# Two-layer trunk: dilated attention, gated spatial MLP, squared-ReLU feed-forward

A Trainium2 kernel in Tile, and a series of changes to it. Each change is traced through the code, then its result is given.

Weights stream as [128, 1024] subs: a DMA on the sync queue fills `raw`, ScalarE copies it to `hi` in F32R, and VectorE writes the remainder to `lo`, from where TensorE multiplies both against the split activations in `hs` or a `half` tile. A list `steps` holds one entry per sub and per mark, and the step loop emits each step's matmuls, then its `after` callback, its hooks and the deferred work. Deferred work sits in `queue` (attention and layer norm, emitted under `BUDGET`) and in `due` (the gelu and gate stages), both keyed by the step count `now[0]`. PSUM holds two two-bank `acc` tiles and four one-bank `aux` tiles; most SBUF tags of pool `tp` have one or two slots. `tc.manual_schedule()` keeps the written order, and Tile adds the semaphores and hands a slot on once every accessor of its earlier tile is done.

## The reference

~~~python
import math
import jax, jax.numpy as jnp
from jax import lax
import numpy as np
D_MODEL = 2048
BATCH = 1
SEQ = 256
DEPTH = 2
HEAD_DIM = 128
MIX_WIDTH = D_MODEL
ATTN_HEADS = (MIX_WIDTH // 2) // HEAD_DIM
ATTN_WIDTH = ATTN_HEADS * HEAD_DIM
GMLP_WIDTH = MIX_WIDTH - ATTN_WIDTH
GMLP_GROUPS = 8
GMLP_GROUP_DIM = GMLP_WIDTH // GMLP_GROUPS
CHUNK = 128
DILATED_BRANCHES = ((128, 1), (512, 4), (2048, 16))
ROPE_THETA = 10000.0
D_FF = 4 * D_MODEL
NORM_EPS = 1e-6
LN_EPS = 1e-5
IN_WIDTH = 3 * ATTN_WIDTH + 2 * GMLP_WIDTH
kernel_name = "hybrid_dilated_attn_gmlp_trunk"
def rms_norm(x, g):
    xf = x.astype(jnp.float32)
    y = xf * lax.rsqrt(jnp.mean(xf * xf, axis=-1, keepdims=True) + NORM_EPS)
    return (y * g.astype(jnp.float32)).astype(x.dtype)
def layer_norm(x, g, b):
    xf = x.astype(jnp.float32)
    mu = jnp.mean(xf, axis=-1, keepdims=True)
    xc = xf - mu
    var = jnp.mean(xc * xc, axis=-1, keepdims=True)
    y = xc * lax.rsqrt(var + LN_EPS) * g.astype(jnp.float32) + b.astype(jnp.float32)
    return y.astype(x.dtype)
def rotary(x, pos):
    half = HEAD_DIM // 2
    inv_freq = ROPE_THETA ** (-jnp.arange(half, dtype=jnp.float32) / half)
    ang = pos.astype(jnp.float32)[:, None] * inv_freq[None, :]
    cos = jnp.cos(ang)[None, :, None, :]
    sin = jnp.sin(ang)[None, :, None, :]
    xf = x.astype(jnp.float32)
    x1, x2 = xf[..., :half], xf[..., half:]
    return jnp.concatenate([x1 * cos - x2 * sin, x2 * cos + x1 * sin], axis=-1).astype(x.dtype)
def dilated_branch(q, k, v, window, dilation):
    B, S, H, Dh = q.shape
    blk = window // dilation
    span = dilation * blk
    s_pad = -(-S // span) * span
    nb = s_pad // span
    pad = ((0, 0), (0, s_pad - S), (0, 0), (0, 0))
    def blocks(t):
        return jnp.pad(t, pad).reshape(B, nb, blk, dilation, H, Dh)
    def with_prev(t):
        prev = jnp.concatenate([jnp.zeros_like(t[:, :1]), t[:, :-1]], axis=1)
        return jnp.concatenate([prev, t], axis=2)
    qb = blocks(q)
    kc = with_prev(blocks(k))
    vc = with_prev(blocks(v))
    scores = jnp.einsum('bnqrhd,bnkrhd->bnrhqk', qb, kc,
                        preferred_element_type=jnp.float32) * (Dh ** -0.5)
    qi = jnp.arange(blk)[:, None]
    kj = jnp.arange(2 * blk)[None, :]
    dist = qi - kj + blk
    key_idx = jnp.arange(nb)[:, None, None] * blk - blk + kj[None]
    valid = (dist >= 0)[None] & (dist <= blk)[None] & (key_idx >= 0)
    scores = jnp.where(valid[None, :, None, None], scores, -jnp.inf)
    m = jnp.max(scores, axis=-1, keepdims=True)
    p = jnp.exp(scores - m)
    l = jnp.sum(p, axis=-1, keepdims=True)
    o = jnp.einsum('bnrhqk,bnkrhd->bnqrhd', p / l, vc.astype(jnp.float32))
    lse = jnp.transpose((m + jnp.log(l))[..., 0], (0, 1, 4, 2, 3))
    o = o.reshape(B, s_pad, H, Dh)[:, :S]
    lse = lse.reshape(B, s_pad, H)[:, :S]
    return o, lse
def dilated_attention(q, k, v):
    outs, lses = [], []
    for window, dilation in DILATED_BRANCHES:
        o, lse = dilated_branch(q, k, v, window, dilation)
        outs.append(o)
        lses.append(lse)
    w = jax.nn.softmax(jnp.stack(lses, axis=0), axis=0)
    return jnp.einsum('nbsh,nbshd->bshd', w, jnp.stack(outs, axis=0))
def chunked_gmlp(u, v, ln_g, ln_b, w_s, b_s):
    B, S, _ = u.shape
    nc = S // CHUNK
    v = layer_norm(v.reshape(B, S, GMLP_GROUPS, GMLP_GROUP_DIM), ln_g, ln_b)
    v = v.reshape(B, nc, CHUNK, GMLP_GROUPS, GMLP_GROUP_DIM)
    causal = jnp.tril(jnp.ones((CHUNK, CHUNK), dtype=w_s.dtype))
    sp = jnp.einsum('gts,bcsgd->bctgd', w_s * causal[None], v) \
        + jnp.transpose(b_s)[None, None, :, :, None]
    out = u.reshape(B, nc, CHUNK, GMLP_GROUPS, GMLP_GROUP_DIM) * sp
    return out.reshape(B, S, GMLP_WIDTH)
def setup_inputs(seed: int = 0) -> dict:
    key = jax.random.key(seed)
    ks = jax.random.split(key, 13)
    f32 = jnp.float32
    nrm = lambda k, shape, s: jax.random.normal(k, shape, f32) * s
    return {
        "x": nrm(ks[0], (BATCH, SEQ, D_MODEL), 1.0),
        "norm1_g": 1.0 + nrm(ks[1], (DEPTH, D_MODEL), 0.02),
        "w_in": nrm(ks[2], (DEPTH, D_MODEL, IN_WIDTH), D_MODEL ** -0.5),
        "gmlp_ln_g": 1.0 + nrm(ks[3], (DEPTH, GMLP_GROUPS, GMLP_GROUP_DIM), 0.02),
        "gmlp_ln_b": nrm(ks[4], (DEPTH, GMLP_GROUPS, GMLP_GROUP_DIM), 0.02),
        "w_spatial": nrm(ks[5], (DEPTH, GMLP_GROUPS, CHUNK, CHUNK), CHUNK ** -0.5),
        "b_spatial": 1.0 + nrm(ks[6], (DEPTH, GMLP_GROUPS, CHUNK), 0.1),
        "w_out": nrm(ks[7], (DEPTH, MIX_WIDTH, D_MODEL), MIX_WIDTH ** -0.5),
        "norm2_g": 1.0 + nrm(ks[8], (DEPTH, D_MODEL), 0.02),
        "w_up": nrm(ks[9], (DEPTH, D_MODEL, D_FF), D_MODEL ** -0.5),
        "w_down": nrm(ks[10], (DEPTH, D_FF, D_MODEL), D_FF ** -0.5),
        "final_g": 1.0 + nrm(ks[11], (D_MODEL,), 0.02),
    }
def reference(x, norm1_g, w_in, gmlp_ln_g, gmlp_ln_b, w_spatial, b_spatial,
              w_out, norm2_g, w_up, w_down, final_g):
    B, S, _ = x.shape
    pos = jnp.arange(S, dtype=jnp.int32)
    splits = [ATTN_WIDTH, 2 * ATTN_WIDTH, 3 * ATTN_WIDTH, 3 * ATTN_WIDTH + GMLP_WIDTH]
    for l in range(DEPTH):
        h = rms_norm(x, norm1_g[l])
        z = h @ w_in[l]
        q, k, v, gu, gv = jnp.split(z, splits, axis=-1)
        heads = (B, S, ATTN_HEADS, HEAD_DIM)
        q = rotary(q.reshape(heads), pos)
        k = rotary(k.reshape(heads), pos)
        attn = dilated_attention(q, k, v.reshape(heads)).reshape(B, S, ATTN_WIDTH)
        gm = chunked_gmlp(jax.nn.gelu(gu), jax.nn.gelu(gv), gmlp_ln_g[l], gmlp_ln_b[l],
                          w_spatial[l], b_spatial[l])
        mix = jnp.concatenate([attn.astype(x.dtype), gm.astype(x.dtype)], axis=-1)
        x = x + mix @ w_out[l]
        h2 = rms_norm(x, norm2_g[l])
        x = x + jnp.square(jax.nn.relu(h2 @ w_up[l])) @ w_down[l]
    return rms_norm(x, final_g)
_drawn_inputs = setup_inputs
def setup_inputs(seed=0):
    import zlib
    import numpy as np
    out = dict(_drawn_inputs(seed))
    spreads = {}
    factors = {'norm1_g': 3.218, 'gmlp_ln_g': 7.991, 'gmlp_ln_b': 8.0, 'final_g': 8.41, 'norm2_g': 8.0}
    for name, (base, spread) in spreads.items():
        noise = np.random.default_rng([zlib.crc32(name.encode()), seed]).standard_normal(out[name].shape)
        drawn = base * np.exp(spread * noise) if base else spread * noise
        out[name] = __import__('jax').numpy.asarray(drawn.astype(out[name].dtype))
    for name, factor in factors.items():
        out[name] = (out[name] * factor).astype(out[name].dtype)
    return out
~~~

## The kernel

This version passes the check below.

~~~python
import math
from contextlib import ExitStack
import concourse.bass as bass
import concourse.tile as tile
from concourse import mybir
from concourse._compat import with_exitstack
F32 = mybir.dt.float32
F32R = mybir.dt.float32r
I32 = mybir.dt.int32
AF = mybir.ActivationFunctionType
OP = mybir.AluOpType
AX = mybir.AxisListType
P = 128
D = 2048
S = 256
DEPTH = 2
KC = D // P
NH = 8
AW = NH * P
INW = 5 * AW
DFF = 4 * D
NORM_EPS = 1e-6
LN_EPS = 1e-5
SCALE = P ** -0.5
GC0 = math.sqrt(2.0 / math.pi)
GC1 = GC0 * 0.044715
MAGIC = float(0x5F3759DF)
BRANCHES = ((128, 1), (512, 4), (2048, 16))
NEG = -1.0e30
RAW_BUFS = 4
SUB_BUFS = 7
AHEAD = 5
BUDGET = 1.2
def constants():
    import numpy as np
    half = P // 2
    inv = (10000.0 ** (-np.arange(half, dtype=np.float64) / half)).astype(np.float32)
    ang = (np.arange(S, dtype=np.float32)[:, None] * inv[None, :]).astype(np.float64)
    cos, sin = np.cos(ang).T, np.sin(ang).T
    cos = np.concatenate([cos, cos], 0)
    sin = np.concatenate([-sin, sin], 0)
    d = P + np.arange(P)[:, None] - np.arange(2 * P)[None, :]
    n = np.zeros(d.shape)
    for window, dilation in BRANCHES:
        n += (d >= 0) & (d <= window) & (d % dilation == 0)
    mask = np.where(n > 0, np.log(np.maximum(n, 1)), NEG)
    tri = np.triu(np.ones((P, P)))
    return np.concatenate([cos, sin, mask, tri, np.eye(P)], 1).astype(np.float32)
@with_exitstack
def trunk(ctx: ExitStack, tc: tile.TileContext, layout, xT, consts, gains, w, b_sp, w_sp, out):
    nc = tc.nc
    ctx.enter_context(tc.manual_schedule())
    cp = ctx.enter_context(tc.tile_pool(name="cp", bufs=1))
    wp = ctx.enter_context(tc.tile_pool(name="wp", bufs=1))
    tp = ctx.enter_context(tc.tile_pool(name="tp", bufs=1))
    pacc = ctx.enter_context(tc.tile_pool(name="pacc", bufs=2, space=bass.MemoryType.PSUM))
    paux = ctx.enter_context(tc.tile_pool(name="paux", bufs=4, space=bass.MemoryType.PSUM))
    vec, act, pe = nc.vector, nc.scalar, nc.tensor
    def t32(name, shape, bufs=1, tag=None):
        return tp.tile([P, *shape], F32, name=name, tag=tag or name, bufs=bufs)
    def acc_banks():
        return pacc.tile([P, 2, 512], F32, name="acc", tag="acc")
    def aux_bank():
        return paux.tile([P, 512], F32, name="aux", tag="aux")
    class Sub:
        def __init__(self, *spec):
            self.i = len(layout)
            self.kc, self.n = spec[-2:]
            layout.append(spec)
        def load(self, parts):
            self.raw = wp.tile([P, 1024], F32, name="raw", tag="raw", bufs=RAW_BUFS)
            m = 1024 // parts
            for j in range(parts):
                nc.sync.dma_start(self.raw[:, j * m:(j + 1) * m], w[self.i][:, j * m:(j + 1) * m])
        def split(self, parts):
            hi = wp.tile([P, 1024], F32R, name="hi", tag="hi", bufs=SUB_BUFS)
            lo = wp.tile([P, 1024], F32R, name="lo", tag="lo", bufs=SUB_BUFS)
            m = 1024 // parts
            for j in range(parts):
                r = slice(j * m, (j + 1) * m)
                act.activation(hi[:, r], self.raw[:, r], AF.Copy)
                vec.tensor_tensor(lo[:, r], self.raw[:, r], hi[:, r].bitcast(F32), op=OP.subtract)
            self.hi = hi.rearrange("p (k n) -> p k n", n=self.n)
            self.lo = lo.rearrange("p (k n) -> p k n", n=self.n)
    con = cp.tile([P, 1024], F32, name="con")
    cols = cp.tile([P, (2 * DEPTH + 1) * KC + 2 * DEPTH * NH], F32, name="cols")
    g_all = cols[:, 0:(2 * DEPTH + 1) * KC].rearrange("p (a b) -> p a b", b=KC)
    lnb = cols[:, (2 * DEPTH + 1) * KC:].rearrange("p (a b c) -> p a b c", a=DEPTH, b=2)
    cos, sin = con[:, 0:256], con[:, 256:512]
    mask, tri, ident = con[:, 512:768], con[:, 768:896], con[:, 896:1024]
    ones = cp.tile([P, P], F32, name="ones")
    x = cp.tile([P, KC, S], F32, name="x")
    hs = cp.tile([P, KC, 2, S], F32R, name="hs")
    queue, due = [], []
    now = [0]
    def later(delay, cost, fn):
        queue.append((now[0] + delay, cost, fn))
    def soon(delay, fn):
        due.append((now[0] + delay, fn))
    def run_queue(budget):
        for item in [i for i in due if i[0] <= now[0]]:
            due.remove(item)
            item[1]()
        while queue and queue[0][0] <= now[0] and budget > 0:
            _, cost, fn = queue.pop(0)
            budget -= cost
            fn()
    def run_until(done):
        while not done():
            queue.pop(0)[2]()
    def flush():
        while due:
            due.pop(0)[1]()
        run_until(lambda: not queue)
    class Norm:
        def __init__(self, g):
            self.g = g
            self.acc = []
        def chunks(self, c, n=2):
            for j in range(c, c + n):
                act.activation(hs[:, j, 0, :], x[:, j, :], AF.Copy, scale=g_all[:, self.g, j:j + 1])
                vec.scalar_tensor_tensor(hs[:, j, 1, :], x[:, j, :], g_all[:, self.g, j:j + 1],
                                         hs[:, j, 0, :].bitcast(F32), op0=OP.mult, op1=OP.subtract)
        def square(self, c, alone=False):
            sq = t32("nsq", [2, S], tag="cross", bufs=2) if self.acc else t32("nacc", [2, S])
            act.activation(sq, x[:, c:c + 2, :], AF.Square)
            if not self.acc or alone:
                self.acc.append(sq)
            else:
                vec.tensor_tensor(self.acc[0], self.acc[0], sq, op=OP.add)
        def factor(self):
            ps = aux_bank()
            for tt in range(2):
                n = 0
                for a in self.acc:
                    for j in range(2):
                        n += 1
                        pe.matmul(ps[:, tt:tt + 1], lhsT=a[:, j, tt * P:(tt + 1) * P], rhs=ones[:, 0:1],
                                  start=(tt == 0 and n == 1), stop=(n == 2 * len(self.acc)), skip_group_check=True)
            self.r = t32("nr", [2])
            rsqrt(vec, self.r, ps[:, 0:2], 1.0 / D, NORM_EPS, [2])
            self.diag = t32("ndiag", [2, P])
            for tt in range(2):
                vec.tensor_scalar(self.diag[:, tt, :], ident, self.r[:, tt:tt + 1], None, op0=OP.mult)
        def spread(self, copy=True):
            self.ps = aux_bank()
            pe.matmul(self.ps[:, 0:S], lhsT=ones, rhs=self.diag.rearrange("p a b -> p (a b)"), start=True, stop=True)
            if not copy:
                return
            self.R = t32("nR", [S])
            act.activation(self.R, self.ps[:, 0:S], AF.Copy)
    def rsqrt(e, y, src, scale, eps, shape):
        tag = "x".join(map(str, shape))
        v = t32("rv", shape, tag=f"rv{tag}")
        t = t32("rt", shape, tag=f"rt{tag}")
        vec.tensor_scalar(v, src, scale, eps, op0=OP.mult, op1=OP.add)
        vec.tensor_scalar(t.bitcast(I32), v.bitcast(I32), 1, None, op0=OP.logical_shift_right)
        e.tensor_scalar(y.bitcast(I32), t.bitcast(I32), -1.0, MAGIC, op0=OP.mult, op1=OP.add)
        for _ in range(3):
            e.tensor_tensor(t, y, y, op=OP.mult)
            e.tensor_tensor(t, t, v, op=OP.mult)
            e.tensor_scalar(t, t, -0.5, 1.5, op0=OP.mult, op1=OP.add)
            e.tensor_tensor(y, y, t, op=OP.mult)
    steps = []
    def transposed(name, l, row0, nk, col0, ncols, moving, after, between=None):
        order = [(c, k) for c in range(0, ncols, 256) for k in range(0, nk, 4)]
        if between:
            h = nk // 8
            order[h:2 * h], order[2 * h:3 * h] = order[2 * h:3 * h], order[h:2 * h]
        accs = {}
        for n, (c, k0) in enumerate(order):
            if between and n == nk // 4:
                mark(between)
            wt = Sub(name, l, row0 + k0 * P, col0 + c, 4, 256)
            def mm(wt=wt, k0=k0, c=c):
                if k0 == 0:
                    accs[c] = acc_banks()
                for cb in range(2):
                    ps = accs[c][:, cb, :]
                    for k in range(4):
                        xs = moving(k0 + k)
                        pe.matmul(ps, lhsT=wt.hi[:, k, cb * P:(cb + 1) * P], rhs=xs.rearrange("p a b -> p (a b)"),
                                  start=(k0 + k == 0), stop=False, skip_group_check=True)
                        pe.matmul(ps[:, S:], lhsT=wt.lo[:, k, cb * P:(cb + 1) * P], rhs=xs[:, 0, :],
                                  start=False, stop=(k0 + k == nk - 1), skip_group_check=True)
            steps.append((wt, mm, (lambda c=c: after(c, accs[c])) if k0 + 4 == nk else None))
    def natural(name, l, col0, ncols, after):
        for c in range(0, ncols, 512):
            acc = [None]
            for k0 in range(0, KC, 2):
                wt = Sub(name, l, k0 * P, col0 + c, 2, 512)
                def mm(wt=wt, k0=k0, acc=acc):
                    if k0 == 0:
                        acc[0] = acc_banks()
                    for k in range(2):
                        for tt in range(2):
                            xh = hs[:, k0 + k, 0, tt * P:(tt + 1) * P]
                            xl = hs[:, k0 + k, 1, tt * P:(tt + 1) * P]
                            hi, lo = wt.hi[:, k, :], wt.lo[:, k, :]
                            ps = acc[0][:, tt, :]
                            pe.matmul(ps, lhsT=xh, rhs=hi, start=(k0 + k == 0), stop=False)
                            pe.matmul(ps, lhsT=xh, rhs=lo, start=False, stop=False)
                            pe.matmul(ps, lhsT=xl, rhs=hi, start=False, stop=(k0 + k == KC - 1))
                steps.append((wt, mm, (lambda c=c, acc=acc: after(c, acc[0])) if k0 + 2 == KC else None))
    def mark(fn):
        steps.append((None, fn, None))
    def from_hs(k):
        return hs[:, k, :, :]
    def from_tiles(tiles, n):
        return lambda k: tiles[k // n][0][:, k % n, :, :]
    def new_half(cell):
        cell[0] = tp.tile([P, NH, 2, S], F32R, name="half", tag="half", bufs=2)
    def gelu(z, u, then):
        act.activation(u, z, AF.Square)
        def inner():
            vec.scalar_tensor_tensor(u, u, GC0 / (4 * GC1), z, op0=OP.add, op1=OP.mult)
            act.activation(u, u, AF.Tanh, scale=8 * GC1)
            soon(1, outer)
        def outer():
            then(u, z)
        soon(1, inner)
    def joined(z, ps, scale=1.0):
        cross = t32("cross", [2, S], bufs=2)
        act.activation(cross, ps[:, :, S:], AF.Copy, scale=scale)
        if scale == 1.0:
            vec.tensor_tensor(z, cross, ps[:, :, 0:S], op=OP.add)
        else:
            vec.scalar_tensor_tensor(z, ps[:, :, 0:S], scale, cross, op0=OP.mult, op1=OP.add)
    def update(norm, c, ps, final, last):
        vec.tensor_tensor(x[:, c:c + 2, :], x[:, c:c + 2, :], ps[:, :, 0:S], op=OP.add)
        vec.tensor_tensor(x[:, c:c + 2, :], x[:, c:c + 2, :], ps[:, :, S:], op=OP.add)
        if final:
            if not last:
                norm.chunks(c)
            norm.square(c, last and c == KC - 2)
    def layer(l, n1, n2, n3, last):
        par = {}
        def start():
            sb = t32("spb", [NH, P])
            nc.scalar.dma_start(sb, bass.AP(tensor=b_sp.tensor, offset=b_sp.offset + l * AW,
                                            ap=[[0, P], [P, NH], [1, P]]))
            ws = tp.tile([P, NH, P], F32, name="wsp", tag="wsp", bufs=1)
            nc.scalar.dma_start(ws, w_sp[l])
            par["spb"], par["wsp"] = sb, ws
            nc.gpsimd.tensor_tensor(ws, ws, tri[:, None, :].to_broadcast([P, NH, P]), op=OP.mult)
            par["vt"] = t32("vt", [2, AW])
            par["heads"] = par["normed"] = 0
        def shift():
            for i in range(2):
                ps = aux_bank()
                pe.matmul(ps, lhsT=ones, rhs=par["wsp"][:, 4 * i:4 * i + 4, :].rearrange("p a b -> p (a b)"),
                          start=True, stop=True)
                for g in range(4 * i, 4 * i + 4):
                    sb = par["spb"][:, g, :]
                    vec.scalar_tensor_tensor(sb, ps[:, (g - 4 * i) * P:(g - 4 * i + 1) * P], lnb[:, l, 1, g:g + 1], sb,
                                             op0=OP.mult, op1=OP.add)
        mark(start)
        mix_a, mix_g = [None], [None]
        qk = {}
        def after_v(c, ps):
            for tt in range(2):
                act.activation(par["vt"][:, tt, c:c + 512], ps[:, tt, :], AF.Copy, scale=n1.r[:, tt:tt + 1])
        def rope():
            n1.spread()
            n1.cos, n1.sin = t32("cosR", [S]), t32("sinR", [S])
            vec.tensor_tensor(n1.cos, cos, n1.ps[:, 0:S], op=OP.mult)
            vec.tensor_tensor(n1.sin, sin, n1.ps[:, 0:S], op=OP.mult)
            n1.half = t32("nhalf", [2])
            vec.tensor_scalar(n1.half, n1.r, 0.5, None, op0=OP.mult)
        def after_qk(name, j, ps):
            o = t32(name, [2, S], bufs=2)
            joined(o, ps)
            sw = t32("sw", [2, S], bufs=1, tag="tmpA")
            h = P // 2
            act.activation(sw[0:h], o[h:P], AF.Copy)
            act.activation(sw[h:P], o[0:h], AF.Copy)
            vec.tensor_tensor(o, o, n1.cos[:, None, :].to_broadcast([P, 2, S]), op=OP.mult)
            vec.tensor_tensor(sw, sw, n1.sin[:, None, :].to_broadcast([P, 2, S]), op=OP.mult)
            vec.tensor_tensor(o, o, sw, op=OP.add)
            qk[name] = o
            if name == "q":
                q, k = qk["q"], qk["k"]
                later(2, 3.0, lambda: scores(j, q, k))
        def scores(j, q, k):
            s1, s0 = aux_bank(), aux_bank()
            for h in range(2):
                pe.matmul(s1[:, h * S:(h + 1) * S], lhsT=q[:, h, P:S], rhs=k[:, h, :], start=(h == 0), stop=True,
                          skip_group_check=True)
            for h in range(2):
                pe.matmul(s0[:, h * P:(h + 1) * P], lhsT=q[:, h, 0:P], rhs=k[:, h, 0:P], start=(h == 0), stop=True,
                          skip_group_check=True)
            p1, p0 = t32("p1", [2, S], bufs=1), t32("p0", [2, P], bufs=1)
            m = t32("mx", [2, 2])
            den = t32("den", [2, 2])
            for n, (s, p, w) in enumerate(((s1, p1, S), (s0, p0, P))):
                vec.scalar_tensor_tensor(p, s[:, 0:2 * w].rearrange("p (a b) -> p a b", a=2), SCALE,
                                         mask[:, None, 2 * P - w:].to_broadcast([P, 2, w]), op0=OP.mult, op1=OP.add)
                vec.tensor_reduce(m[:, n, :], p, axis=AX.X, op=OP.max, negate=True)
                for h in range(2):
                    act.activation(p[:, h, :], p[:, h, :], AF.Exp, bias=m[:, n, h:h + 1],
                                   accum_out=den[:, n, h:h + 1])
            later(1, 1.5, lambda: normalise(j, p1, p0, den))
        def normalise(j, p1, p0, den):
            vec.reciprocal(den, den)
            for n, p in enumerate((p1, p0)):
                for h in range(2):
                    act.activation(p[:, h, :], p[:, h, :], AF.Copy, scale=den[:, n, h:h + 1])
            later(1, 0.5, lambda: turn(j, p1, p0))
        def turn(j, p1, p0):
            pts = []
            for h in range(2):
                ps = aux_bank()
                for n, src in enumerate((p0[:, h, :], p1[:, h, 0:P], p1[:, h, P:S])):
                    pe.transpose(ps[:, n * P:(n + 1) * P], src, ident)
                pt = t32("pt", [3 * P], bufs=2)
                act.activation(pt, ps[:, 0:3 * P], AF.Copy)
                pts.append(pt)
            later(1, 1.0, lambda: values(j, pts))
        def values(j, pts):
            ps = aux_bank()
            vt = par["vt"]
            for h in range(2):
                c = (2 * j + h) * P
                pe.matmul(ps[:, h * S:(h + 1) * S], lhsT=vt[:, 0, c:c + P], rhs=pts[h][:, 0:S], start=(h == 0),
                          stop=False, skip_group_check=True)
                pe.matmul(ps[:, h * S + P:(h + 1) * S], lhsT=vt[:, 1, c:c + P], rhs=pts[h][:, S:3 * P], start=False,
                          stop=True, skip_group_check=True)
            if mix_a[0] is None:
                new_half(mix_a)
            to_half(mix_a[0], 2 * j, ps.rearrange("p (a b) -> p a b", a=2))
            par["heads"] += 1
        def to_half(t, c, src):
            act.activation(t[:, c:c + 2, 0, :], src, AF.Copy)
            vec.tensor_tensor(t[:, c:c + 2, 1, :], src, t[:, c:c + 2, 0, :].bitcast(F32), op=OP.subtract)
        def after_gv(c, ps):
            z, u = t32("gz", [2, 512], tag="tmpB"), t32("gu", [2, 512], tag="tmpA")
            for tt in range(2):
                act.activation(z[:, tt, :], ps[:, tt, :], AF.Copy, scale=n1.half[:, tt:tt + 1])
            def then(u, z):
                run_until(lambda: par["heads"] == 4)
                if c == 0:
                    par["y"] = t32("gy", [2, AW], tag="vt")
                    par["mv"] = t32("mv", [2, NH, 2])
                vec.scalar_tensor_tensor(par["y"][:, :, c:c + 512], u, 1.0, z, op0=OP.add, op1=OP.mult)
                later(1, 1.5, lambda: stats(c // P))
            gelu(z, u, then)
        def stats(g0):
            y, mv = par["y"], par["mv"]
            st = t32("bst", [2, 4, 6])
            for tt in range(2):
                for g in range(4):
                    vec.bn_stats(st[:, tt, g, :], y[:, tt, (g0 + g) * P:(g0 + g + 1) * P])
            for tt in range(2):
                for g in range(4):
                    vec.bn_aggr(mv[:, tt, g0 + g, :], st[:, tt, g, :])
            later(0, 1.0, lambda: layer_norm(g0))
        def layer_norm(g0):
            y, mv = par["y"], par["mv"]
            r = t32("lr", [2, 4])
            rsqrt(nc.gpsimd, r, mv[:, :, g0:g0 + 4, 1], 1.0, LN_EPS, [2, 4])
            for g in range(4):
                for tt in range(2):
                    yg = y[:, tt, (g0 + g) * P:(g0 + g + 1) * P]
                    nc.gpsimd.tensor_scalar(yg, yg, mv[:, tt, g0 + g, 0:1], r[:, tt, g:g + 1],
                                            op0=OP.subtract, op1=OP.mult)
            par["normed"] += 4
        def spatial(g0):
            run_until(lambda: par["normed"] > g0)
            ps = aux_bank()
            for h in range(2):
                for c in range(2):
                    pe.matmul(ps[:, (2 * h + c) * P:(2 * h + c + 1) * P],
                              lhsT=par["y"][:, c, (g0 + h) * P:(g0 + h + 1) * P],
                              rhs=par["wsp"][:, g0 + h, :], start=(h == 0 and c == 0), stop=True, skip_group_check=True)
            return ps
        def after_gu(c, ps):
            z, u = t32("uz", [2, S], tag="tmpB"), t32("ug", [2, S], tag="tmpA")
            joined(z, ps, 0.5)
            vec.tensor_tensor(z, z, n1.R[:, None, :].to_broadcast([P, 2, S]), op=OP.mult)
            def then(u, z):
                ps = spatial(c // P)
                vec.scalar_tensor_tensor(u, u, 1.0, z, op0=OP.add, op1=OP.mult)
                soon(1, lambda: gate(c // P, u, ps))
            gelu(z, u, then)
        def gate(g0, u, ps):
            sp = t32("sp", [2, S], tag="cross", bufs=2)
            for h in range(2):
                g = g0 + h
                vec.scalar_tensor_tensor(sp[:, h, :].rearrange("p (a b) -> p a b", a=2),
                                         ps[:, h * S:(h + 1) * S].rearrange("p (a b) -> p a b", a=2),
                                         lnb[:, l, 0, g:g + 1],
                                         par["spb"][:, g, None, :].to_broadcast([P, 2, P]),
                                         op0=OP.mult, op1=OP.add)
            vec.tensor_tensor(u, u, sp, op=OP.mult)
            if mix_g[0] is None:
                new_half(mix_g)
            to_half(mix_g[0], g0, u)
        base = len(steps)
        natural("w_in", l, 2 * AW, AW, after_v)
        if l == 0:
            for i in range(KC // 4):
                hook(base + 2 + i, lambda i=i: (n1.square(4 * i), n1.square(4 * i + 2)))
        hook(base + 6, n1.factor)
        hook(base + 8, rope)
        hook(base + 10, shift)
        for j in range(4):
            transposed("w_in", l, 0, KC, AW + j * 256, 256, from_hs, lambda c, ps, j=j: after_qk("k", j, ps))
            transposed("w_in", l, 0, KC, j * 256, 256, from_hs, lambda c, ps, j=j: after_qk("q", j, ps))
        natural("w_in", l, 4 * AW, AW, after_gv)
        transposed("w_in", l, 0, KC, 3 * AW, AW, from_hs, after_gu)
        both = from_tiles([mix_a, mix_g], NH)
        transposed("w_out", l, 0, KC, 0, D, both, lambda c, ps: update(n2, c // P, ps, True, False), between=flush)
        hid = [[None] for _ in range(8)]
        def after_up(e):
            def f(c, ps):
                if hid[e][0] is None:
                    new_half(hid[e])
                z = t32("mz", [2, S], tag="tmpA")
                joined(z, ps)
                vec.tensor_tensor(z, z, n2.R[:, None, :].to_broadcast([P, 2, S]), op=OP.mult)
                vec.scalar_tensor_tensor(z, z, 0.0, z, op0=OP.max, op1=OP.mult)
                to_half(hid[e][0], c // P, z)
            return f
        base = len(steps)
        for e in range(9):
            if e < 8:
                transposed("w_up", l, 0, KC, e * 1024, 1024, from_hs, after_up(e))
            if e:
                transposed("w_down", l, (e - 1) * 1024, 8, 0, D, from_tiles([hid[e - 1]], NH),
                           lambda c, ps, e=e: update(n3, c // P, ps, e == 8, last))
        hook(base + 1, n2.factor)
        hook(base + 2, n2.spread)
    hooks = {}
    def hook(i, fn):
        hooks.setdefault(i, []).append(fn)
    norms = [Norm(i) for i in range(2 * DEPTH + 1)]
    for l in range(DEPTH):
        layer(l, norms[2 * l], norms[2 * l + 1], norms[2 * l + 2], l == DEPTH - 1)
    subs = [wt for wt, _, _ in steps if wt is not None]
    loaded, split = [0], [0]
    def load_to(n, parts=1):
        while loaded[0] < min(n, len(subs)):
            subs[loaded[0]].load(parts)
            loaded[0] += 1
    def split_to(n, parts=1):
        while split[0] < min(n, len(subs)):
            subs[split[0]].split(parts)
            split[0] += 1
            load_to(split[0] + RAW_BUFS)
    xv = xT.rearrange("(k p) t -> p k t", p=P)
    def load_x(c, n):
        nc.sync.dma_start(x[:, c:c + n, :], xv[:, c:c + n, :])
    nc.scalar.dma_start(cols, gains)
    load_x(0, 2)
    load_to(1, 2)
    for c in range(2, 8, 2):
        load_x(c, 2)
        load_to(1 + c // 2)
    nc.scalar.dma_start(con, consts)
    vec.memset(ones, 1.0)
    for c in range(0, KC, 2):
        norms[0].chunks(c, 2)
        if c < 4:
            split_to(c // 2 + 1, 2)
        elif c < 10:
            split_to(c // 2 + 1)
        if 2 <= c < 10:
            load_x(c + 6, 2)
    done = 0
    for n, (wt, mm, after) in enumerate(steps):
        now[0] = done
        if wt is None:
            mm()
        else:
            split_to(done + 1 + AHEAD)
            mm()
            done += 1
            if after is not None:
                after()
        for fn in hooks.get(n, []):
            fn()
        run_queue(BUDGET)
    flush()
    n = norms[-1]
    n.factor()
    n.spread(copy=False)
    ov = out.rearrange("(k p) t -> p k t", p=P)
    for c in range(KC):
        vec.scalar_tensor_tensor(x[:, c, :], x[:, c, :], g_all[:, n.g, c:c + 1], n.ps[:, 0:S], op0=OP.mult, op1=OP.mult)
        if c % 2:
            nc.sync.dma_start(ov[:, c - 1:c + 1, :], x[:, c - 1:c + 1, :])
def kernel(x, norm1_g, w_in, gmlp_ln_g, gmlp_ln_b, w_spatial, b_spatial, w_out, norm2_g, w_up, w_down, final_g):
    import numpy as np
    import concourse.bacc as bacc
    from concourse.bass_utils import run_bass_kernel_spmd
    a = {k: np.asarray(v) for k, v in locals().items() if k not in ("np", "bacc", "run_bass_kernel_spmd")}
    gains = np.stack([v for l in range(DEPTH) for v in (a["norm1_g"][l], a["norm2_g"][l])] + [a["final_g"]])
    norm = np.stack([a["gmlp_ln_g"], a["gmlp_ln_b"]], 1)
    arrays = {
        "xT": a["x"][0].T,
        "consts": constants(),
        "gains": np.concatenate([gains.reshape(-1, P).T, norm.reshape(-1, P).T], 1),
        "b_sp": a["b_spatial"],
        "w_sp": a["w_spatial"].transpose(0, 3, 1, 2),
    }
    arrays = {f"in_{k}": np.ascontiguousarray(v) for k, v in arrays.items()}
    nc = bacc.Bacc("TRN2", target_bir_lowering=False, num_devices=1)
    def dram(k, shape, kind="ExternalInput"):
        return nc.dram_tensor(k, shape, F32, kind=kind).ap()
    ap = {k: dram(k, v.shape) for k, v in arrays.items()}
    count = sum(a[k].size for k in ("w_in", "w_out", "w_up", "w_down")) // (P * 1024)
    layout = []
    with tile.TileContext(nc) as tc:
        trunk(tc, layout, ap["in_xT"], ap["in_consts"], ap["in_gains"], dram("in_w", (count, P, 1024)),
              ap["in_b_sp"], ap["in_w_sp"], dram("out", (D, S), "ExternalOutput"))
    w = np.empty((count, P, 1024), np.float32)
    for i, (k, l, r0, c0, kc, n) in enumerate(layout):
        w[i].reshape(P, kc, n)[:] = a[k][l, r0:r0 + kc * P, c0:c0 + n].reshape(kc, P, n).transpose(1, 0, 2)
    arrays["in_w"] = w
    r = run_bass_kernel_spmd(nc, [arrays], core_ids=[0])
    return np.ascontiguousarray(r.results[0]["out"].T)[None]
~~~

## The check

Each version is built for the chip and then run in the instruction-level simulator with its race detector on. The run must end, and the outputs must be finite and agree with the reference within bounds. A version can fail by a data race (a PSUM bank conflict among them), a semaphore race, a deadlock, NaN or inf, wrong values, a read of memory that it has not written, or a refusal by the build. The simulator fills memory that was never written with NaN and refuses most reads of bytes that still belong to an earlier tile. Tile gives a tile its slot at its first write; tiles of one tag take their slots in the order in which the code first writes them, while other ready work may be reordered; a deadlock over slots is found when the kernel is built.

## Change 1, to the kernel above

~~~diff
--- before.py
+++ after.py
@@ -268,7 +268,7 @@
             n1.half = t32("nhalf", [2])
             vec.tensor_scalar(n1.half, n1.r, 0.5, None, op0=OP.mult)
         def after_qk(name, j, ps):
-            o = t32(name, [2, S], bufs=2)
+            o = t32(name, [2, S], bufs=2 if name == "k" else 1)
             joined(o, ps)
             sw = t32("sw", [2, S], bufs=1, tag="tmpA")
             h = P // 2
~~~

The change gives the tag "q" in after_qk one slot in place of two, while "k" keeps two. Two things are to be checked: whether scores for one head pair is emitted, with its last read of q, before joined first writes the next pair's q, and whether the q and k captured by the deferred lambda are still that pair's live tiles when scores runs.

In layer 0, pair `j` takes its `q` subs at steps 20+8j to 23+8j, so `after_qk` for "q" runs with `now[0]` = 23+8j and `later(2, 3.0, ...)` sets `scores` for 25+8j. The pair before ran `scores`, `normalise`, `turn` and `values` at 17, 18, 19 and 20+8j, so `scores` heads the queue and `BUDGET` lets it out at 25+8j. Its four matmuls, with `lhsT=q[:, h, P:S]` and `lhsT=q[:, h, 0:P]`, are the last reads of that `q`. `joined` writes the next `q` at 31+8j, six steps later, when every accessor of the one slot is already emitted. Layer 1 has the same distances, and `flush` in "w_out" hands it an empty queue.

`q, k = qk["q"], qk["k"]` binds locals, and the lambda captures these and the parameter `j`. The write to `qk["k"]` at 27+8j leaves them alone. That next `k` takes the other of two slots; pair `j`'s own `k` slot is first rewritten at 35+8j. At 25+8j both captured tiles are live.

Verdict: it passes the check.

Result: the version passed the check.

## Change 2, to the kernel above

~~~diff
--- before.py
+++ after.py
@@ -258,6 +258,11 @@
         mix_a, mix_g = [None], [None]
         qk = {}
         def after_v(c, ps):
+            if l == 0 and c == 0:
+                soon(5, lambda: values_in(c, ps))
+            else:
+                values_in(c, ps)
+        def values_in(c, ps):
             for tt in range(2):
                 act.activation(par["vt"][:, tt, c:c + 512], ps[:, tt, :], AF.Copy, scale=n1.r[:, tt:tt + 1])
         def rope():
~~~

The change postpones layer 0's first evacuation of values from PSUM into vt by five steps, through soon and a new values_in. Two things are to be checked: whether values_in reads the first acc tile before the third acc tile is first written in that slot, and whether n1.r and both column halves of vt are written before their readers are emitted.

`natural` gives each 512-column half eight subs, so the first `acc` tile is written in steps 0 to 7 and the second in steps 8 to 15, each in its own slot of two banks. `after_v` for `c` = 0 runs with `now[0]` = 7 and `soon(5, ...)` makes the entry due at 12. `run_queue` at step 12 meets `i[0] <= now[0]` and emits `values_in` with the captured `c` and `ps`. The third `acc` tile, of the first "k" pair, is first written at step 16. The first tile's only reader is emitted four steps before its slot is wanted.

In layer 0 `mark(start)` is step entry 0, so `base` is 1 and `hook(base + 6, n1.factor)` falls at `now[0]` = 6. `n1.r` is therefore written before step 12. `start` has made `par["vt"]`; columns 0 to 511 are written at step 12, and columns 512 to 1023 at step 15 by the direct call. The first `values` comes from the chain 23, 25, 26, 27, 28, so `vt` is whole when it is read.

Verdict: it passes the check.

Result: the version passed the check.

## Change 3, on top of change 2

~~~diff
--- before.py
+++ after.py
@@ -28,8 +28,8 @@
 BRANCHES = ((128, 1), (512, 4), (2048, 16))
 NEG = -1.0e30
 RAW_BUFS = 4
-SUB_BUFS = 7
-AHEAD = 5
+HI_BUFS = 8
+LO_BUFS = 7
 BUDGET = 1.2
 def constants():
     import numpy as np
@@ -72,16 +72,19 @@
             m = 1024 // parts
             for j in range(parts):
                 nc.sync.dma_start(self.raw[:, j * m:(j + 1) * m], w[self.i][:, j * m:(j + 1) * m])
-        def split(self, parts):
-            hi = wp.tile([P, 1024], F32R, name="hi", tag="hi", bufs=SUB_BUFS)
-            lo = wp.tile([P, 1024], F32R, name="lo", tag="lo", bufs=SUB_BUFS)
+        def high(self, parts):
+            self.h = wp.tile([P, 1024], F32R, name="hi", tag="hi", bufs=HI_BUFS)
+            self.hi = self.h.rearrange("p (k n) -> p k n", n=self.n)
+            m = 1024 // parts
+            for j in range(parts):
+                act.activation(self.h[:, j * m:(j + 1) * m], self.raw[:, j * m:(j + 1) * m], AF.Copy)
+        def low(self, parts):
+            lo = wp.tile([P, 1024], F32R, name="lo", tag="lo", bufs=LO_BUFS)
+            self.lo = lo.rearrange("p (k n) -> p k n", n=self.n)
             m = 1024 // parts
             for j in range(parts):
                 r = slice(j * m, (j + 1) * m)
-                act.activation(hi[:, r], self.raw[:, r], AF.Copy)
-                vec.tensor_tensor(lo[:, r], self.raw[:, r], hi[:, r].bitcast(F32), op=OP.subtract)
-            self.hi = hi.rearrange("p (k n) -> p k n", n=self.n)
-            self.lo = lo.rearrange("p (k n) -> p k n", n=self.n)
+                vec.tensor_tensor(lo[:, r], self.raw[:, r], self.h[:, r].bitcast(F32), op=OP.subtract)
     con = cp.tile([P, 1024], F32, name="con")
     cols = cp.tile([P, (2 * DEPTH + 1) * KC + 2 * DEPTH * NH], F32, name="cols")
     g_all = cols[:, 0:(2 * DEPTH + 1) * KC].rearrange("p (a b) -> p a b", b=KC)
@@ -97,10 +100,11 @@
         queue.append((now[0] + delay, cost, fn))
     def soon(delay, fn):
         due.append((now[0] + delay, fn))
-    def run_queue(budget):
+    def run_due():
         for item in [i for i in due if i[0] <= now[0]]:
             due.remove(item)
             item[1]()
+    def run_queue(budget):
         while queue and queue[0][0] <= now[0] and budget > 0:
             _, cost, fn = queue.pop(0)
             budget -= cost
@@ -236,6 +240,8 @@
     def layer(l, n1, n2, n3, last):
         par = {}
         def start():
+            if l == 0:
+                nc.scalar.dma_start(con, consts)
             sb = t32("spb", [NH, P])
             nc.scalar.dma_start(sb, bass.AP(tensor=b_sp.tensor, offset=b_sp.offset + l * AW,
                                             ap=[[0, P], [P, NH], [1, P]]))
@@ -254,7 +260,8 @@
                     sb = par["spb"][:, g, :]
                     vec.scalar_tensor_tensor(sb, ps[:, (g - 4 * i) * P:(g - 4 * i + 1) * P], lnb[:, l, 1, g:g + 1], sb,
                                              op0=OP.mult, op1=OP.add)
-        mark(start)
+        if l:
+            mark(start)
         mix_a, mix_g = [None], [None]
         qk = {}
         def after_v(c, ps):
@@ -402,12 +409,15 @@
             to_half(mix_g[0], g0, u)
         base = len(steps)
         natural("w_in", l, 2 * AW, AW, after_v)
+        d = 0
         if l == 0:
+            d = 7
             for i in range(KC // 4):
-                hook(base + 2 + i, lambda i=i: (n1.square(4 * i), n1.square(4 * i + 2)))
-        hook(base + 6, n1.factor)
-        hook(base + 8, rope)
-        hook(base + 10, shift)
+                hook(base + 6 + i, lambda i=i: (n1.square(4 * i), n1.square(4 * i + 2)))
+            hook(base + 4, start)
+        hook(base + d + 3, n1.factor)
+        hook(base + d + 6, rope)
+        hook(base + d + 8, shift)
         for j in range(4):
             transposed("w_in", l, 0, KC, AW + j * 256, 256, from_hs, lambda c, ps, j=j: after_qk("k", j, ps))
             transposed("w_in", l, 0, KC, j * 256, 256, from_hs, lambda c, ps, j=j: after_qk("q", j, ps))
@@ -442,42 +452,47 @@
     for l in range(DEPTH):
         layer(l, norms[2 * l], norms[2 * l + 1], norms[2 * l + 2], l == DEPTH - 1)
     subs = [wt for wt, _, _ in steps if wt is not None]
-    loaded, split = [0], [0]
+    n_load, n_high, n_low = [0], [0], [0]
     def load_to(n, parts=1):
-        while loaded[0] < min(n, len(subs)):
-            subs[loaded[0]].load(parts)
-            loaded[0] += 1
-    def split_to(n, parts=1):
-        while split[0] < min(n, len(subs)):
-            subs[split[0]].split(parts)
-            split[0] += 1
-            load_to(split[0] + RAW_BUFS)
+        while n_load[0] < min(n, len(subs)):
+            subs[n_load[0]].load(parts)
+            n_load[0] += 1
+    def high_to(n, parts=1):
+        while n_high[0] < min(n, len(subs)):
+            subs[n_high[0]].high(parts)
+            n_high[0] += 1
+    def low_to(n, parts=1):
+        while n_low[0] < min(n, len(subs)):
+            subs[n_low[0]].low(parts)
+            n_low[0] += 1
     xv = xT.rearrange("(k p) t -> p k t", p=P)
-    def load_x(c, n):
-        nc.sync.dma_start(x[:, c:c + n, :], xv[:, c:c + n, :])
+    def load_x(c):
+        if c < KC:
+            nc.sync.dma_start(x[:, c:c + 2, :], xv[:, c:c + 2, :])
     nc.scalar.dma_start(cols, gains)
-    load_x(0, 2)
-    load_to(1, 2)
-    for c in range(2, 8, 2):
-        load_x(c, 2)
-        load_to(1 + c // 2)
-    nc.scalar.dma_start(con, consts)
     vec.memset(ones, 1.0)
-    for c in range(0, KC, 2):
-        norms[0].chunks(c, 2)
-        if c < 4:
-            split_to(c // 2 + 1, 2)
-        elif c < 10:
-            split_to(c // 2 + 1)
-        if 2 <= c < 10:
-            load_x(c + 6, 2)
+    for i in range(RAW_BUFS):
+        load_x(2 * i)
+        load_to(i + 1, 2 if i == 0 else 1)
+    for i in range(2):
+        norms[0].chunks(2 * i)
+        high_to(i + 1, 2 - i)
+        low_to(i + 1, 2 - i)
     done = 0
     for n, (wt, mm, after) in enumerate(steps):
         now[0] = done
         if wt is None:
             mm()
         else:
-            split_to(done + 1 + AHEAD)
+            ahead = LO_BUFS - 2 if done > 12 else min(2 + done // 2, LO_BUFS - 2)
+            if done + 2 < KC // 2:
+                norms[0].chunks(2 * done + 4)
+            high_to(done + 2 + ahead)
+            run_due()
+            low_to(done + 1 + ahead)
+            if n_load[0] < n_low[0] + RAW_BUFS:
+                load_x(2 * n_load[0])
+                load_to(n_low[0] + RAW_BUFS)
             mm()
             done += 1
             if after is not None:
~~~

The change separates Sub.split into high and low, interleaves the x loads and chunks with the first steps, and moves start, square, factor, rope and shift. Two things are to be checked: whether factor writes n1.r before the postponed values_in reads it, and whether load_x covers every pair of x chunks as n_load advances, before chunks and square read them.

In layer 0 `base` is 0 and `d` is 7, so `factor` is hooked at step 10. `soon(5, ...)` at step 7 makes `values_in` due at 12, after `n1.r` is written.

The preamble calls `load_x` with 0, 2, 4 and 6. Step 0 calls `load_x(8)`, then `load_to(7)` moves `n_load` from 4 to 7; step 1 calls `load_x(14)`. Chunks 10 to 13 of `x` stay unwritten. This fault shows only when instructions execute, and an earlier one stops the build.

`HI_BUFS = 8` adds a 4 KiB slot. Per partition, `wp` holds 4 `raw`, 8 `hi` and 7 `lo` tiles: 76 KiB. `cp` holds 52.9 KiB, of which `hs` is 32 and `x` 16. In `tp`, `half` takes 32, `vt` 8, "k" and "q" 4 each, `cross`, `tmpA`, `tmpB`, `spb` and `wsp` 20, `pt` 3, `nacc` and `p1` 4, and five 1 KiB tiles 5: 80 KiB before the small ones. The sum is 208.9 KiB; the Trainium skill's page "SBUF — State Buffer" gives about 208 usable, so pool `tp` cannot be placed.

Verdict: the build refuses it.

Result: the version was refused by the build.

~~~text
ValueError: Not enough space for pool "tp" with 80.59375 kb per partition, max_allocated=0 in MemoryType.SB. There was 78.90625 kb per partition left
  Pool allocated at kernel.py:55
  line 534, in kernel: trunk(tc, layout, ap["in_xT"], ap["in_consts"], ap["in_gains"], dram("in_w", (count, P, 1024)),
~~~

## Change 4, on top of change 1

This one passes the check and is taken as given; some later changes start from it.

~~~diff
--- before.py
+++ after.py
@@ -28,8 +28,8 @@
 BRANCHES = ((128, 1), (512, 4), (2048, 16))
 NEG = -1.0e30
 RAW_BUFS = 4
-SUB_BUFS = 7
-AHEAD = 5
+HI_BUFS = 8
+LO_BUFS = 7
 BUDGET = 1.2
 def constants():
     import numpy as np
@@ -72,16 +72,19 @@
             m = 1024 // parts
             for j in range(parts):
                 nc.sync.dma_start(self.raw[:, j * m:(j + 1) * m], w[self.i][:, j * m:(j + 1) * m])
-        def split(self, parts):
-            hi = wp.tile([P, 1024], F32R, name="hi", tag="hi", bufs=SUB_BUFS)
-            lo = wp.tile([P, 1024], F32R, name="lo", tag="lo", bufs=SUB_BUFS)
+        def high(self, parts):
+            self.h = wp.tile([P, 1024], F32R, name="hi", tag="hi", bufs=HI_BUFS)
+            self.hi = self.h.rearrange("p (k n) -> p k n", n=self.n)
+            m = 1024 // parts
+            for j in range(parts):
+                act.activation(self.h[:, j * m:(j + 1) * m], self.raw[:, j * m:(j + 1) * m], AF.Copy)
+        def low(self, parts):
+            lo = wp.tile([P, 1024], F32R, name="lo", tag="lo", bufs=LO_BUFS)
+            self.lo = lo.rearrange("p (k n) -> p k n", n=self.n)
             m = 1024 // parts
             for j in range(parts):
                 r = slice(j * m, (j + 1) * m)
-                act.activation(hi[:, r], self.raw[:, r], AF.Copy)
-                vec.tensor_tensor(lo[:, r], self.raw[:, r], hi[:, r].bitcast(F32), op=OP.subtract)
-            self.hi = hi.rearrange("p (k n) -> p k n", n=self.n)
-            self.lo = lo.rearrange("p (k n) -> p k n", n=self.n)
+                vec.tensor_tensor(lo[:, r], self.raw[:, r], self.h[:, r].bitcast(F32), op=OP.subtract)
     con = cp.tile([P, 1024], F32, name="con")
     cols = cp.tile([P, (2 * DEPTH + 1) * KC + 2 * DEPTH * NH], F32, name="cols")
     g_all = cols[:, 0:(2 * DEPTH + 1) * KC].rearrange("p (a b) -> p a b", b=KC)
@@ -97,10 +100,11 @@
         queue.append((now[0] + delay, cost, fn))
     def soon(delay, fn):
         due.append((now[0] + delay, fn))
-    def run_queue(budget):
+    def run_due():
         for item in [i for i in due if i[0] <= now[0]]:
             due.remove(item)
             item[1]()
+    def run_queue(budget):
         while queue and queue[0][0] <= now[0] and budget > 0:
             _, cost, fn = queue.pop(0)
             budget -= cost
@@ -236,6 +240,8 @@
     def layer(l, n1, n2, n3, last):
         par = {}
         def start():
+            if l == 0:
+                nc.scalar.dma_start(con, consts)
             sb = t32("spb", [NH, P])
             nc.scalar.dma_start(sb, bass.AP(tensor=b_sp.tensor, offset=b_sp.offset + l * AW,
                                             ap=[[0, P], [P, NH], [1, P]]))
@@ -437,42 +443,44 @@
     for l in range(DEPTH):
         layer(l, norms[2 * l], norms[2 * l + 1], norms[2 * l + 2], l == DEPTH - 1)
     subs = [wt for wt, _, _ in steps if wt is not None]
-    loaded, split = [0], [0]
+    n_load, n_high, n_low = [0], [0], [0]
+    xv = xT.rearrange("(k p) t -> p k t", p=P)
     def load_to(n, parts=1):
-        while loaded[0] < min(n, len(subs)):
-            subs[loaded[0]].load(parts)
-            loaded[0] += 1
-    def split_to(n, parts=1):
-        while split[0] < min(n, len(subs)):
-            subs[split[0]].split(parts)
-            split[0] += 1
-            load_to(split[0] + RAW_BUFS)
-    xv = xT.rearrange("(k p) t -> p k t", p=P)
-    def load_x(c, n):
-        nc.sync.dma_start(x[:, c:c + n, :], xv[:, c:c + n, :])
+        while n_load[0] < min(n, len(subs)):
+            c = 2 * n_load[0]
+            if c < KC:
+                nc.sync.dma_start(x[:, c:c + 2, :], xv[:, c:c + 2, :])
+            subs[n_load[0]].load(parts)
+            n_load[0] += 1
+    def high_to(n, parts=1):
+        while n_high[0] < min(n, len(subs)):
+            subs[n_high[0]].high(parts)
+            n_high[0] += 1
+    def low_to(n, parts=1):
+        while n_low[0] < min(n, len(subs)):
+            subs[n_low[0]].low(parts)
+            n_low[0] += 1
     nc.scalar.dma_start(cols, gains)
-    load_x(0, 2)
-    load_to(1, 2)
-    for c in range(2, 8, 2):
-        load_x(c, 2)
-        load_to(1 + c // 2)
-    nc.scalar.dma_start(con, consts)
     vec.memset(ones, 1.0)
-    for c in range(0, KC, 2):
-        norms[0].chunks(c, 2)
-        if c < 4:
-            split_to(c // 2 + 1, 2)
-        elif c < 10:
-            split_to(c // 2 + 1)
-        if 2 <= c < 10:
-            load_x(c + 6, 2)
+    for i in range(RAW_BUFS):
+        load_to(i + 1, 2 if i == 0 else 1)
+    for i in range(2):
+        norms[0].chunks(2 * i)
+        high_to(i + 1, 2 - i)
+        low_to(i + 1, 2 - i)
     done = 0
     for n, (wt, mm, after) in enumerate(steps):
         now[0] = done
         if wt is None:
             mm()
         else:
-            split_to(done + 1 + AHEAD)
+            ahead = LO_BUFS - 2 if done > 12 else min(2 + done // 2, LO_BUFS - 2)
+            if done + 2 < KC // 2:
+                norms[0].chunks(2 * done + 4)
+            high_to(done + 2 + ahead)
+            run_due()
+            low_to(done + 1 + ahead)
+            load_to(n_low[0] + RAW_BUFS)
             mm()
             done += 1
             if after is not None:
~~~

## Change 5, on top of change 4

~~~diff
--- before.py
+++ after.py
@@ -260,10 +260,16 @@
                     sb = par["spb"][:, g, :]
                     vec.scalar_tensor_tensor(sb, ps[:, (g - 4 * i) * P:(g - 4 * i + 1) * P], lnb[:, l, 1, g:g + 1], sb,
                                              op0=OP.mult, op1=OP.add)
-        mark(start)
+        if l:
+            mark(start)
         mix_a, mix_g = [None], [None]
         qk = {}
         def after_v(c, ps):
+            if l == 0 and c == 0:
+                soon(5, lambda: values_in(c, ps))
+            else:
+                values_in(c, ps)
+        def values_in(c, ps):
             for tt in range(2):
                 act.activation(par["vt"][:, tt, c:c + 512], ps[:, tt, :], AF.Copy, scale=n1.r[:, tt:tt + 1])
         def rope():
@@ -403,12 +409,15 @@
             to_half(mix_g[0], g0, u)
         base = len(steps)
         natural("w_in", l, 2 * AW, AW, after_v)
+        d = 0
         if l == 0:
+            d = 7
             for i in range(KC // 4):
-                hook(base + 2 + i, lambda i=i: (n1.square(4 * i), n1.square(4 * i + 2)))
-        hook(base + 6, n1.factor)
-        hook(base + 8, rope)
-        hook(base + 10, shift)
+                hook(base + 6 + i, lambda i=i: (n1.square(4 * i), n1.square(4 * i + 2)))
+            hook(base + 4, start)
+        hook(base + d + 3, n1.factor)
+        hook(base + d + 6, rope)
+        hook(base + d + 8, shift)
         for j in range(4):
             transposed("w_in", l, 0, KC, AW + j * 256, 256, from_hs, lambda c, ps, j=j: after_qk("k", j, ps))
             transposed("w_in", l, 0, KC, j * 256, 256, from_hs, lambda c, ps, j=j: after_qk("q", j, ps))
@@ -460,6 +469,10 @@
         while n_low[0] < min(n, len(subs)):
             subs[n_low[0]].low(parts)
             n_low[0] += 1
+    xv = xT.rearrange("(k p) t -> p k t", p=P)
+    def load_x(c):
+        if c < KC:
+            nc.sync.dma_start(x[:, c:c + 2, :], xv[:, c:c + 2, :])
     nc.scalar.dma_start(cols, gains)
     vec.memset(ones, 1.0)
     for i in range(RAW_BUFS):
~~~

The change postpones layer 0's first values_in, moves start, square, factor, rope and shift to other steps, and defines a load_x helper beside load_to. Two things are to be checked: whether n1.r, con and vt are ready in the new order when values_in and rope use them, and whether every pair of x chunks is loaded before chunks and square read it.

Layer 0 appends no `mark(start)`, so `base` is 0 and step `n` has `done` = n up to the mark in "w_out". `start`, hooked at step 4, issues the DMA of `con`, then reads `tri` and creates `par["vt"]`. The squares run at steps 6 to 9; `factor` at step 10 reads `ident` and writes `n1.r`; `rope` at step 13 reads `cos` and `sin`. `after_v` for `c` = 0 at step 7 makes `values_in` due at 12, and `run_due` emits it there, two steps behind `factor`. Its `acc` slot is first rewritten at step 16. The other half of `vt` follows at step 15, and `values` first reads `vt` at step 28. Layer 1 has `mark(start)` and `d` = 0: `factor` at `base + 3` precedes `after_v` at `base + 7`.

`load_to` itself loads pair `2 * n_load[0]`; the new `load_x` is only defined. Pairs 0 to 6 come in the preamble, 8, 10 and 12 in `load_to(7)` of step 0, and 14 in `load_to(8)` of step 1. `chunks` reads pair 8 at step 2 and pair 14 at step 5, and the squares start at step 6, so all are loaded.

Verdict: it passes the check.

Result: the version passed the check.

## Change 6, on top of change 4

~~~diff
--- before.py
+++ after.py
@@ -260,10 +260,16 @@
                     sb = par["spb"][:, g, :]
                     vec.scalar_tensor_tensor(sb, ps[:, (g - 4 * i) * P:(g - 4 * i + 1) * P], lnb[:, l, 1, g:g + 1], sb,
                                              op0=OP.mult, op1=OP.add)
-        mark(start)
+        if l:
+            mark(start)
         mix_a, mix_g = [None], [None]
         qk = {}
         def after_v(c, ps):
+            if l == 0 and c == 0:
+                soon(5, lambda: values_in(c, ps))
+            else:
+                values_in(c, ps)
+        def values_in(c, ps):
             for tt in range(2):
                 act.activation(par["vt"][:, tt, c:c + 512], ps[:, tt, :], AF.Copy, scale=n1.r[:, tt:tt + 1])
         def rope():
@@ -403,12 +409,15 @@
             to_half(mix_g[0], g0, u)
         base = len(steps)
         natural("w_in", l, 2 * AW, AW, after_v)
+        d = 0
         if l == 0:
+            d = 7
             for i in range(KC // 4):
-                hook(base + 2 + i, lambda i=i: (n1.square(4 * i), n1.square(4 * i + 2)))
-        hook(base + 6, n1.factor)
-        hook(base + 8, rope)
-        hook(base + 10, shift)
+                hook(base + 6 + i, lambda i=i: (n1.square(4 * i), n1.square(4 * i + 2)))
+            hook(base + 4, start)
+        hook(base + d + 3, n1.factor)
+        hook(base + d + 6, rope)
+        hook(base + d + 8, shift)
         for j in range(4):
             transposed("w_in", l, 0, KC, AW + j * 256, 256, from_hs, lambda c, ps, j=j: after_qk("k", j, ps))
             transposed("w_in", l, 0, KC, j * 256, 256, from_hs, lambda c, ps, j=j: after_qk("q", j, ps))
@@ -460,9 +469,14 @@
         while n_low[0] < min(n, len(subs)):
             subs[n_low[0]].low(parts)
             n_low[0] += 1
+    xv = xT.rearrange("(k p) t -> p k t", p=P)
+    def load_x(c):
+        if c < KC:
+            nc.sync.dma_start(x[:, c:c + 2, :], xv[:, c:c + 2, :])
     nc.scalar.dma_start(cols, gains)
     vec.memset(ones, 1.0)
     for i in range(RAW_BUFS):
+        load_x(2 * i)
         load_to(i + 1, 2 if i == 0 else 1)
     for i in range(2):
         norms[0].chunks(2 * i)
@@ -480,7 +494,9 @@
             high_to(done + 2 + ahead)
             run_due()
             low_to(done + 1 + ahead)
-            load_to(n_low[0] + RAW_BUFS)
+            if n_load[0] < n_low[0] + RAW_BUFS:
+                load_x(2 * n_load[0])
+                load_to(n_low[0] + RAW_BUFS)
             mm()
             done += 1
             if after is not None:
~~~

The change postpones layer 0's first values_in, moves several hooks, and adds load_x calls ahead of load_to, which keeps its own x loads. Two things are to be checked: whether every DMA into x is emitted before the reads and updates of those chunks, and whether factor writes n1.r before values_in reads it at its postponed step.

The preamble emits `load_x(2 * i)` for 0, 2, 4 and 6, and `load_to` loads each of these pairs again. At step 0 `n_load` is 4 and `n_low` + 4 is 7, so `load_x(8)` comes before the pairs 8, 10 and 12 of `load_to(7)`. Step 1 emits `load_x(14)` and pair 14 again. From step 2 the argument is 16 or more and `if c < KC` stops it. `chunks` reads pair 0 after the preamble, pair 8 at step 2 and pair 14 at step 5; the squares run at steps 6 to 9 and `update` writes `x` from step 85. The Trainium skill's page "DMA: Bandwidth & Descriptors" says that only a completion semaphore orders two DMAs; Tile tracks write-after-write on `x` and supplies that wait. Both copies bring the same bytes of `xT`, so every read sees them.

With no `mark(start)` in layer 0, `base` is 0 and `hook(base + d + 3, n1.factor)` is step 10. `soon(5, ...)` at step 7 gives 12, where `run_due` emits `values_in`. `n1.r` is written two steps before it is read.

Verdict: it passes the check.

Result: the version passed the check.

## Change 7, on top of change 4

~~~diff
--- before.py
+++ after.py
@@ -260,10 +260,16 @@
                     sb = par["spb"][:, g, :]
                     vec.scalar_tensor_tensor(sb, ps[:, (g - 4 * i) * P:(g - 4 * i + 1) * P], lnb[:, l, 1, g:g + 1], sb,
                                              op0=OP.mult, op1=OP.add)
-        mark(start)
+        if l:
+            mark(start)
         mix_a, mix_g = [None], [None]
         qk = {}
         def after_v(c, ps):
+            if l == 0 and c == 0:
+                soon(5, lambda: values_in(c, ps))
+            else:
+                values_in(c, ps)
+        def values_in(c, ps):
             for tt in range(2):
                 act.activation(par["vt"][:, tt, c:c + 512], ps[:, tt, :], AF.Copy, scale=n1.r[:, tt:tt + 1])
         def rope():
@@ -403,12 +409,15 @@
             to_half(mix_g[0], g0, u)
         base = len(steps)
         natural("w_in", l, 2 * AW, AW, after_v)
+        d = 0
         if l == 0:
+            d = 7
             for i in range(KC // 4):
-                hook(base + 2 + i, lambda i=i: (n1.square(4 * i), n1.square(4 * i + 2)))
-        hook(base + 6, n1.factor)
-        hook(base + 8, rope)
-        hook(base + 10, shift)
+                hook(base + 6 + i, lambda i=i: (n1.square(4 * i), n1.square(4 * i + 2)))
+            hook(base + 4, start)
+        hook(base + d + 3, n1.factor)
+        hook(base + d + 6, rope)
+        hook(base + d + 8, shift)
         for j in range(4):
             transposed("w_in", l, 0, KC, AW + j * 256, 256, from_hs, lambda c, ps, j=j: after_qk("k", j, ps))
             transposed("w_in", l, 0, KC, j * 256, 256, from_hs, lambda c, ps, j=j: after_qk("q", j, ps))
@@ -444,12 +453,8 @@
         layer(l, norms[2 * l], norms[2 * l + 1], norms[2 * l + 2], l == DEPTH - 1)
     subs = [wt for wt, _, _ in steps if wt is not None]
     n_load, n_high, n_low = [0], [0], [0]
-    xv = xT.rearrange("(k p) t -> p k t", p=P)
     def load_to(n, parts=1):
         while n_load[0] < min(n, len(subs)):
-            c = 2 * n_load[0]
-            if c < KC:
-                nc.sync.dma_start(x[:, c:c + 2, :], xv[:, c:c + 2, :])
             subs[n_load[0]].load(parts)
             n_load[0] += 1
     def high_to(n, parts=1):
@@ -460,9 +465,14 @@
         while n_low[0] < min(n, len(subs)):
             subs[n_low[0]].low(parts)
             n_low[0] += 1
+    xv = xT.rearrange("(k p) t -> p k t", p=P)
+    def load_x(c):
+        if c < KC:
+            nc.sync.dma_start(x[:, c:c + 2, :], xv[:, c:c + 2, :])
     nc.scalar.dma_start(cols, gains)
     vec.memset(ones, 1.0)
     for i in range(RAW_BUFS):
+        load_x(2 * i)
         load_to(i + 1, 2 if i == 0 else 1)
     for i in range(2):
         norms[0].chunks(2 * i)
@@ -480,7 +490,9 @@
             high_to(done + 2 + ahead)
             run_due()
             low_to(done + 1 + ahead)
-            load_to(n_low[0] + RAW_BUFS)
+            if n_load[0] < n_low[0] + RAW_BUFS:
+                load_x(2 * n_load[0])
+                load_to(n_low[0] + RAW_BUFS)
             mm()
             done += 1
             if after is not None:
~~~

The change postpones layer 0's first values_in, moves several hooks, and takes the x loads out of load_to into load_x calls made beside it. Two things are to be checked: whether the load_x calls reach every pair of x chunks however far load_to advances n_load, and whether start and factor precede the first uses of con, vt and n1.r.

`load_to` now advances `n_load` without touching `x`, and one `load_x` call stands before it. The preamble calls `load_x` with 0, 2, 4 and 6 and leaves `n_load` at 4. At step 0 `ahead` is 2 and `low_to(3)` makes `n_low` 3, so `load_x(8)` is called once and `load_to(7)` moves `n_load` by three. At step 1 `n_low` is 4: `load_x(14)` is called and `load_to(8)` follows. At step 2 the argument is 16, which `if c < KC` skips. The pairs loaded are 0, 2, 4, 6, 8 and 14; chunks 10 to 13 of `x` have no writer before their readers. At step 3 `norms[0].chunks(2 * done + 4)` is `chunks(10)`, and its `act.activation(hs[:, j, 0, :], x[:, j, :], ...)` reads `x[:, 10, :]`, which was never written.

The second place holds: `start` at step 4 loads `con` and creates `vt`, `factor` at step 10 writes `n1.r`, and `values_in` is due at 12. The read of `x` at step 3 comes before all of these.

Verdict: it reads memory that it has not written, or goes out of bounds.

Result: the version read memory that it had not written, or went out of bounds.

~~~text
RuntimeError: Attempt to read data for sbuf tensor x_75 (id: 9) accessed memory that's uninitialized
~~~

## Change 8, to the kernel above

~~~diff
--- before.py
+++ after.py
@@ -101,6 +101,7 @@
         for item in [i for i in due if i[0] <= now[0]]:
             due.remove(item)
             item[1]()
+    def run_queue(budget):
         while queue and queue[0][0] <= now[0] and budget > 0:
             _, cost, fn = queue.pop(0)
             budget -= cost
@@ -236,6 +237,8 @@
     def layer(l, n1, n2, n3, last):
         par = {}
         def start():
+            if l == 0:
+                nc.scalar.dma_start(con, consts)
             sb = t32("spb", [NH, P])
             nc.scalar.dma_start(sb, bass.AP(tensor=b_sp.tensor, offset=b_sp.offset + l * AW,
                                             ap=[[0, P], [P, NH], [1, P]]))
~~~

The change inserts a line def run_queue(budget): between the loops over due and queue, and adds a load of con in layer 0's start. Two things are to be checked: whether the additional DMA into con is ordered before the reads of mask, tri and ident, and whether callbacks in due are emitted before the tmpA and tmpB tiles they use lose their slots.

The preamble's `nc.scalar.dma_start(con, consts)` stands before the step loop, and `start` in step entry 0 issues the same copy again. `tri` is read later in `start`, `ident` in `factor`, `cos` and `sin` in `rope`, and `mask` in `scores`. Tile orders the two writes of `con` and the reads after them, and the bytes are equal, so the first place holds.

The second `def run_queue(budget):` replaces the first, so the step loop drains `queue` only. `after_gv` at step 55 puts `inner` in `due`; `flush` emits it behind sub 83. "tmpB" has one slot, and the second `gz` wants it at step 63, while the first still has `inner` and `outer` as readers to come.

Written order is kept, and ScalarE and VectorE take their queues first in, first out. ScalarE holds at the second `gz`; the `hi` copy of sub 69 is behind it. The four `raw` slots stay with subs 69 to 72, so sub 73 cannot load. Both `acc` slots wait for ScalarE reads, so the third tile waits. VectorE holds at the `lo` of sub 69, in front of `inner`, which alone leads to the slot's release.

Verdict: it deadlocks.

Result: the version deadlocked.

~~~text
DeadlockException: Deadlock detected!
Tile raw_1800 (needed by I-1801, InstDMACopy from kernel.py::74) is waiting for a slot of tag 'raw' (without tag= or offset=, a tile's tag is its name) of pool 'wp' (bufs=4); all of that tag's slots are held by raw_1723, raw_1741, raw_1759, raw_1777.
Tile gz_1791 (needed by I-1793, InstActivation from kernel.py::341) is waiting for a slot of tag 'tmpB' of pool 'tp' (bufs=1); all of that tag's slots are held by gz_1641.
Tile acc_1898 (needed by I-1899, InstMatmult from kernel.py::183) is waiting for a slot of tag 'acc' (without tag= or offset=, a tile's tag is its name) of pool 'pacc' (bufs=2); all of that tag's slots are held by acc_1652, acc_1802.
If the tiles on a line above must be live at the same time, raise bufs= for their tag or give some of them another tag.
[cut]
~~~
